# A change to a kernel

A Trainium2 kernel in raw Bass. Each change is traced through the code before it is run; then its result is given, and at the end why.

## The inputs

From the reference program:

~~~python
D_MODEL = 1024
BATCH = 1
SEQ = 512
DEPTH = 2
DEC_BATCH = 8
DEC_SEQ = 16
PAST_LEN = 1024
CHUNK = 64
N_META = 16
Q_BLOCK = 128
EPS = 1e-6
MLA_HEADS = 8
QK_NOPE = 64
QK_ROPE = 32
V_HEAD = 64
Q_LORA = 256
KV_LORA = 128
ROPE_THETA = 10000.0
HG_HEADS = 4
HG_DK = 128
HG_DV = 128
D_FF = 2816
CONV_W = 3
MLA_WIDTH = MLA_HEADS * V_HEAD
HG_KW = HG_HEADS * HG_DK
HG_WIDTH = HG_HEADS * HG_DV
MIX_WIDTH = MLA_WIDTH + HG_WIDTH
IN_WIDTH = Q_LORA + KV_LORA + QK_ROPE + 2 * HG_KW + 2 * HG_WIDTH
kernel_name = 'hymba_mla_hgrn2_convglu_stream_step'
_drawn_inputs = setup_inputs
def setup_inputs(seed: int = 0) -> dict:
    key = jax.random.key(seed)
    ks = jax.random.split(key, 26)
    f32 = jnp.float32
    def nrm(k, shape, scale=1.0):
        return jax.random.normal(k, shape, f32) * scale
    def gain(k, shape):
        return 1.0 + 0.05 * jax.random.normal(k, shape, f32)
    return {
        'x_prompt': nrm(ks[0], (BATCH, SEQ, D_MODEL)),
        'x_sample': nrm(ks[1], (DEC_BATCH, DEC_SEQ, D_MODEL)),
        'cache_kv_latent': nrm(ks[2], (DEPTH, DEC_BATCH, PAST_LEN, KV_LORA)),
        'cache_k_rope': nrm(ks[3], (DEPTH, DEC_BATCH, PAST_LEN, QK_ROPE)),
        'state_hgrn': nrm(ks[4], (DEPTH, DEC_BATCH, HG_HEADS, HG_DK, HG_DV), 0.5),
        'state_ffn_conv': nrm(ks[5], (DEPTH, DEC_BATCH, CONV_W - 1, D_FF)),
        'meta_tokens': nrm(ks[6], (N_META, D_MODEL)),
        'w_in': nrm(ks[7], (DEPTH, D_MODEL, IN_WIDTH), D_MODEL ** -0.5),
        'norm_mix_pre': gain(ks[8], (DEPTH, D_MODEL)),
        'norm_mix_post': gain(ks[9], (DEPTH, D_MODEL)),
        'q_norm': gain(ks[10], (DEPTH, Q_LORA)),
        'kv_norm': gain(ks[11], (DEPTH, KV_LORA)),
        'w_uq': nrm(ks[12], (DEPTH, Q_LORA, MLA_HEADS * (QK_NOPE + QK_ROPE)), Q_LORA ** -0.5),
        'w_uk': nrm(ks[13], (DEPTH, KV_LORA, MLA_HEADS, QK_NOPE), KV_LORA ** -0.5),
        'w_uv': nrm(ks[14], (DEPTH, KV_LORA, MLA_HEADS, V_HEAD), KV_LORA ** -0.5),
        'hg_lower_bounds': 1.0 + 0.1 * jax.random.normal(ks[15], (DEPTH, HG_KW), f32),
        'hg_out_norm': gain(ks[16], (DEPTH, HG_DV)),
        'w_out': nrm(ks[17], (DEPTH, MIX_WIDTH, D_MODEL), MIX_WIDTH ** -0.5),
        'norm_ffn_pre': gain(ks[18], (DEPTH, D_MODEL)),
        'norm_ffn_post': gain(ks[19], (DEPTH, D_MODEL)),
        'w_ffn_up': nrm(ks[20], (DEPTH, D_MODEL, 2 * D_FF), D_MODEL ** -0.5),
        'ffn_conv_w': nrm(ks[21], (DEPTH, CONV_W, D_FF), CONV_W ** -0.5),
        'ffn_conv_b': nrm(ks[22], (DEPTH, D_FF), 0.01),
        'w_ffn_down': nrm(ks[23], (DEPTH, D_FF, D_MODEL), D_FF ** -0.5),
        'final_norm': gain(ks[24], (D_MODEL,)),
    }
def setup_inputs(seed=0):
    import zlib
    import numpy as np
    out = dict(_drawn_inputs(seed))
    spreads = {}
    factors = {'q_norm': 4.356, 'ffn_conv_b': 6.862}
    for name, (base, spread) in spreads.items():
        noise = np.random.default_rng([zlib.crc32(name.encode()), seed]).standard_normal(out[name].shape)
        drawn = base * np.exp(spread * noise) if base else spread * noise
        out[name] = __import__('jax').numpy.asarray(drawn.astype(out[name].dtype))
    for name, factor in factors.items():
        out[name] = (out[name] * factor).astype(out[name].dtype)
    return out
~~~

## The kernel

This version passes the check below. Parts that the changes do not touch are left out, as marked.

~~~python
from contextlib import ExitStack
import numpy as np
import concourse.bass as bass
from concourse import mybir
F32 = mybir.dt.float32
F32R = mybir.dt.float32r
U8 = mybir.dt.uint8
BF16 = mybir.dt.bfloat16
ALU = mybir.AluOpType
ACT = mybir.ActivationFunctionType
AX_X = mybir.AxisListType.X
P = 128
D = 1024
KD = D // P
DEPTH = 2
META = 16
SEQ = 512
DB, DT = 8, 16
SAMP = DB * DT
PT = META + SEQ
T = PT + SAMP
HALF = T // 2
# ... lines 23 to 25 left out
HM, NOPE, ROPE, VH = 8, 64, 32, 64
QL, KL = 256, 128
HG = 4
FF = 2816
KF = FF // P
FH = KF // 2
# ... lines 32 to 38 left out
N_IN, N_UQ, N_OUT, N_UP, N_DOWN = 20, 2, KD, 2 * FH, FH
PIECES = N_IN + N_UQ + N_OUT + 2 * (N_UP + N_DOWN)
P_UQ = N_IN
# ... lines 42 to 44 left out
RAW, SPL = 2, 3
T_HG = 0
T_LAT = T_HG + 4 * HG
T_UQ = T_LAT + 4
Q_ORDER = [0, 1, 2, 3, 6, 7, 5, 4]
T_UK = T_UQ + HM
T_OUT = T_UK + HM // 2
T_UP = [T_OUT + KD, T_OUT + KD + 2 * FH + KD]
T_DOWN = [t + 2 * FH for t in T_UP]
TILES = T_DOWN[1] + KD
# ... lines 55 to 57 left out
def build(nc, a):
    ctx = ExitStack()
    sems = {}
    def sb(stack, name, shape, dt=F32):
        return stack.enter_context(nc.sbuf_tensor(name, shape, dt))
    with ctx:
        def S(name):
            if name not in sems:
                sems[name] = ctx.enter_context(nc.semaphore(name))
            return sems[name]
        X = sb(ctx, "X", [P, KD, T])
        Y = sb(ctx, "Y", [P, KD, T])
        Hh = sb(ctx, "Hh", [P, KD, T], F32R)
        Hl = sb(ctx, "Hl", [P, KD, T], F32R)
# ... lines 72 to 89 left out
        R = sb(ctx, "R", [P, T])
# ... lines 91 to 93 left out
        kvn = sb(mix, "kvn", [P, T])
        kpe = sb(mix, "kpe", [P, T])
        ob = sb(mix, "ob", [P, HG, T])
        wA = sb(mix, "wA", [P, 1024])
# ... lines 98 to 102 left out
        DE = sb(hg, "DE", [P, 2, T])
# ... lines 104 to 108 left out
        dec = sb(hg, "dec", [P, DB])
        hg.close()
        att = ExitStack()
# ... lines 112 to 119 stand in the diff
        v_meta = R[0:META, 128:128 + HM * VH]
        pt_meta = acc[0:META, 0:SEQ]
        p_mm = acc[0:META, SEQ:SEQ + P]
        pt_mm = Pp_[0:META, 1872:2000]
# ... lines 124 to 134 stand in the diff
        ntok = cpe[0:DT, 1, :]
        def qpe(b, x=0):
            return (acc, R)[b // 4][64 + 32 * x:96 + 32 * x, P * (b % 4):P * (b % 4) + P]
        sa.close()
# ... lines 139 to 148 left out
        def pb(name):
            return ctx.enter_context(nc.psum_tensor(name, [P, 1024], F32))
        G = [pb("G0"), pb("G1")]
# ... lines 152 to 158 stand in the diff
            return ap.rearrange("p (a n) -> p a n", n=n)
        def samples(ap, w=DT):
            return ap.rearrange("p (b t) -> p b t", t=w)
        NORM_SQ = [0, 1, 1, 1, 2, 1, 1, KD, 0, KD]
        N_NORM = len(NORM_SQ)
        N_MIXPRE, N_CQ, N_CKV, N_MIXPOST, N_FFNPRE, N_FFNPOST = 0, 4, 5, 7, 8, 9
        N_HG = [1, 2, 3, 6]
# ... lines 166 to 177 left out
        def sq_free(c):
            return adder[c - 2]
        LV = len(LEVELS)
        SPLITS = 4 * KD + 2
        def slot_use(tt):
            return tt // 2 + 1
        def stored(p):
            return p + 4 if p < T_LAT else p - T_LAT if p < N_IN else p
        def piece_end(g):
            l, p = divmod(g, PIECES)
            if p < N_IN:
                return "tile", l * TILES + p + 1
# ... lines 190 to 193 left out
            for hf in range(2):
                if P_UP[hf] <= p < P_DOWN[hf]:
                    return "tile", l * TILES + T_UP[hf] + p - P_UP[hf] + 1
                if P_DOWN[hf] <= p < P_DOWN[hf] + N_DOWN:
                    i = p - P_DOWN[hf]
                    if i == N_DOWN - 1:
                        return "tile", l * TILES + T_DOWN[hf] + KD
                    return "w_mid", (2 * l + hf) * (N_DOWN - 1) + i + 1
        def down_ends(hf):
# ... lines 203 to 209 stand in the diff
            if h % 2 == 0:
                return Pp_[:, (0, 144, 416, 816)[j]:(0, 144, 416, 816)[j] + n]
# ... lines 212 to 240 left out
        def _(sp):
# ... lines 242 to 272 left out
            for k in range(KD):
                sp.wait_ge(S("y_scaled"), k + 1)
                sp.dma_start(a["o_y"][k, :, cols_of(0)], Y[:, k, cols_of(0)]).then_inc(S("out"), 16)
            for i in range(KD // 2):
                sp.wait_ge(S("y_scaled"), KD + i + 1)
                sp.dma_start(a["o_y"][i, :, cols_of(1)], Y[:, i, cols_of(1)]).then_inc(S("out"), 16)
                sp.wait_ge(S("y_out"), i + 1)
                sp.dma_start(a["o_y"][KD // 2 + i, :, cols_of(1)], Y[:, KD // 2 + i, cols_of(1)]).then_inc(S("out"), 16)
        @block.gpsimd
        def _(pool):
            pool.memset(zero[:, :], 0.0).then_inc(S("zero"), 1)
            pool.wait_ge(S("zero"), 1)
            def decay_state(l, h):
                n = l * HG + h
                pool.wait_ge(S("dec"), n + 1)
                pool.wait_ge(S("o"), n + 1)
                s3 = S0[:, h % 2, :].rearrange("p (b v) -> p b v", b=DB)
                pool.tensor_tensor(s3, s3, dec[:, :].rearrange("p (b a) -> p b a", a=1).broadcast_to([P, DB, P]),
                                   ALU.mult).then_inc(S("s0_decayed"), 1)
            def add_rotated(l, i):
                tt, h = l * TILES + T_UQ + i, Q_ORDER[i]
                pool.wait_ge(S(f"evac{tt % 2}"), slot_use(tt))
                pool.tensor_tensor(Y[64:96, h, :], Y[64:96, h, :], tmp[64:96, i % 2, :], ALU.add)\
                    .then_inc(S("rotated"), 1)
                pool.wait_ge(S("rotated"), l * HM + i + 1)
            def split_out(l, heads):
                pool.wait_ge(S("tile"), l * TILES + T_UQ)
                for h in heads:
                    n = l * HG + h
                    pool.wait_ge(S("ob"), n + 1)
                    pool.tensor_tensor(Hh[:, 4 + h, :], ob[:, h, :], zero[:, 0:1].broadcast_to([P, T]), ALU.add)\
                        .then_inc(S("ob_hi"), 1)
# ... lines 305 to 314 stand in the diff
            for l in range(DEPTH):
                for h in range(HG):
# ... lines 317 to 323 left out
                for i in range(4):
                    x, r = i // 2, i % 2
                    if l or i:
                        pool.wait_ge(S("qpe"), 4 * l + i)
                    pool.tensor_copy((acc, R)[x][64 + 32 * r:96 + 32 * r, 0:512].rearrange("p (b h t) -> p h b t", h=HM, t=DT),
                                           Y[64:96, :, PT + 64 * x:PT + 64 * x + 64].rearrange("p h (b t) -> p h b t", t=DT))\
                        .then_inc(S("qpe"), 1)
                pool.wait_ge(S("qpe"), 4 * l + 4)
# ... lines 332 to 334 left out
        def _(pe):
            def mm(out, lhsT, rhs, start=True, stop=True):
                return pe.matmul(out, lhsT, rhs, start=start, stop=stop, skip_group_check=True)
# ... lines 338 to 340 left out
            def norm_sum(n, ps):
                sem, c = adder[squares(n + 1) - 1]
                pe.wait_ge(S(sem), c)
                mm(bank(ps, 1), ones[:, :], acc[:, cols_of(1)]).then_inc(S("ssum"), 1)
            def norm_sum_a(done, ps):
                pe.wait_ge(S("acc_a"), done)
                mm(bank(ps, 0), ones[:, :], acc[:, cols_of(0)]).then_inc(S("ssum_a"), 1)
            def square_half(i, x, k):
                pe.wait_ge(S("sqh"), 2 * KD * i + KD * x + k + 1)
                mm(bank(WA, x), ones[:, :], sq[:, k % 2, cols_of(x)], k == 0, k == KD - 1).then_inc(S("sqh_summed"), 1)
            def square_sum(n, k, ps=WA):
                c = squares(n) + k
                if k == 0:
                    pe.wait_ge(S("rstd"), n)
                pe.wait_ge(S("sq"), c + 1)
                for x in range(2):
                    m = mm(ps[:, 512 * x:512 * x + HALF], ones[:, :], sq[:, c % 2, HALF * x:HALF * x + HALF],
# ... lines 358 to 368 stand in the diff
                    tile_free(tt)
                for i in range(lo, hi):
# ... lines 371 to 375 left out
                    last = i == len(chunks) - 1
                    for x in range(2):
                        o = bank(PS(tt), x)
                        cs = slice(HALF * x, HALF * x + HALF)
# ... lines 380 to 391 left out
            def half_tile(tt, chunks, rh, rl, x, part, done):
                for i in range(*part):
# ... lines 394 to 396 left out
                    o, last = bank(PS(tt), x), i == len(chunks) - 1
# ... lines 398 to 433 left out
            def level(l, h, lv):
# ... lines 435 to 450 left out
                for j in range(4):
                    cs = slice(META + P * j, META + P * j + P)
# ... lines 453 to 466 left out
            def turns(l, h):
                n = l * HG + h
                tv = l * TILES + T_HG + 4 * h
                pe.wait_ge(S(f"evac{tv % 2}"), slot_use(tv))
                pe.wait_ge(S("A_taken"), (n + 1) * LV)
                to_tokens(WA, hv(h)).then_inc(S("v_turned"), 1)
                pe.wait_ge(S("kG"), n + 1)
                pe.wait_ge(S("rstd"), l * N_NORM + N_HG[h])
                to_tokens(WB, hk(h)).then_inc(S("k_turned"), 1)
            def state_sums(l, h):
                n = l * HG + h
                pe.wait_ge(S("tok"), 2 * (n + 1))
                def sample_pair(r):
                    rows, c = slice(32 * r, 32 * r + 32), 512 * (r % 2) + 256 * (r // 2)
# ... lines 481 to 485 left out
                mm(WA[:, 512:512 + P], ktok[0:META, 640:640 + P], vtok[0:META, 640:640 + P]).then_inc(S("dS"), 1)
# ... lines 487 to 489 left out
            def head_out(l, h):
# ... lines 491 to 500 left out
                for b in range(DB):
                    e = mm(WA[:, 640 + DT * b:640 + DT * b + DT], S0[:, h % 2, P * b:P * b + P],
                           hq(h)[:, PT + DT * b:PT + DT * b + DT], False, b == DB - 1)
                e.then_inc(S("o"), 1)
# ... lines 505 to 515 stand in the diff
                            w = min(n, c + 512)
                            e = mm(ps[:, c:w], Y[0:100, h, META + P * j:META + P * j + P], KT[0:100, h, c:w])
                    e.then_inc(S("scores"), 1)
            def meta_turn(l):
# ... lines 520 to 536 stand in the diff
                    tr(WB[:, 512 + P * (j - 1):512 + P * j], Pp(h, j)[:, META + P:META + 2 * P])
# ... lines 538 to 550 stand in the diff
                mm(o, v_meta[:, VH * h:VH * h + VH], pt_meta, False, True).then_inc(S("oa"), 1)
            def sample_scores(l, b, part=None):
                if part != 1:
# ... lines 554 to 556 left out
                    else:
                        pe.wait_ge(S("exp"), (l + 1) * NU)
                ps = (WA, G[0])[b % 2]
                xs = range(2) if part is None else (part,)
                for x in xs:
                    mm(ps[:, 512 * x:512 * x + 512], ql[:, P * b:P * b + P], ckT[:, b % 2, 512 * x:512 * x + 512], True, False)
                for x in xs:
# ... lines 564 to 578 stand in the diff
                    pe.wait_ge(S("Pt"), (l + 1) * NU)
                for x in range(2):
                    if b:
                        pe.wait_ge(S("s_Pt"), 3 * (l * DB + b - 1) + x + 1)
                    for c in range(4):
                        e = tr(G[1][:, 512 * x + P * c:512 * x + P * c + P],
                               Ps[:, b % 2, P * (4 * x + c):P * (4 * x + c) + P])
                    e.then_inc(S("s_turned"), 1)
                if b:
                    pe.wait_ge(S("s_Pt"), 3 * (l * DB + b))
                tr(WB[0:DT, 0:P], Ps[:, b % 2, PAST:PAST + DT]).then_inc(S("s_turned"), 1)
            def sample_out(l, b):
                pe.wait_ge(S("s_Pt"), 3 * (l * DB + b + 1))
                pe.wait_ge(S(f"ct_in{b % 2}"), 16 * (l * DB // 2 + b // 2 + 1))
                o = WB[:, 512:512 + P]
                if b:
                    pe.wait_ge(S("ol_taken"), l * DB + b)
                mm(o, ntok[:, P * b:P * b + P], Pts[0:DT, 8 * P:9 * P], True, False)
                for c in range(PC):
                    e = mm(o, ctok[:, b % 2, P * c:P * c + P], Pts[:, P * c:P * c + P], False, c == PC - 1)
                e.then_inc(S("s_oa"), 1)
            for l in range(DEPTH):
                g0, t0, n0 = l * PIECES, l * TILES, l * N_NORM
# ... lines 602 to 605 left out
                pe.wait_ge(S("rstd"), n0 + N_MIXPRE + 1)
# ... lines 607 to 610 left out
                def queries(i):
                    g, h = g0 + P_UQ + i // 4, Q_ORDER[i]
                    tile(t0 + T_UQ + i, [(g, 256 * (h % 4) + k * P, k) for k in range(2)], cqh, cql,
                         lambda k: pe.wait_ge(S("hl"), l * SPLITS + 2 * KD + 2))
# ... lines 615 to 653 left out
                    head_out(l, h)
                    fill(h, 14)
# ... lines 656 to 707 stand in the diff
                        sample_scores(l, 0)
                    prompt_out(l, h - 1)
# ... lines 710 to 722 stand in the diff
                        out_tile(0, (0, 4))
                pe.wait_ge(S("ol_taken"), (l + 1) * DB)
                for h in range(HM):
                    e = mm(WA[0:VH, P * h:P * h + P], wA[:, 512 + VH * h:512 + VH * h + VH], OL[:, h, :])
# ... lines 727 to 738 left out
                for hf in range(2):
                    for i in range(2 * FH):
                        if not hf and i == 3:
                            pe.wait_ge(S("rstd"), n0 + N_FFNPRE + 1)
# ... lines 743 to 756 left out
        def _(act):
            count, last = {}, []
            def did(ins, name, at=None):
                count[name] = at or count.get(name, 0) + 1
                last[:] = [name]
                ins.then_inc(S(name), 1)
            def prev():
                if last:
                    act.wait_ge(S(last[0]), count[last[0]])
            def f(*args, **kw):
                prev()
                return act.activation(*args, **kw)
            def step(ins):
                did(ins, "act")
# ... lines 771 to 783 left out
            def rstd(n, ps, width, dst):
# ... lines 785 to 817 left out
            def evac(tt, ins):
                did(ins, f"evac{tt % 2}", slot_use(tt))
            def w_high(l, p):
                g = l * PIECES + p
                if g >= DEPTH * PIECES:
                    return
                act.wait_ge(S(f"w_in{g % RAW}"), 16 * (g // RAW + 1))
                if g >= SPL:
                    act.wait_ge(S(piece_end(g - SPL)[0]), piece_end(g - SPL)[1])
                did(f(whi[:, g % SPL, :], wraw[:, g % RAW, :], ACT.Copy), "w_hi")
            for l in range(DEPTH):
                t0, n0 = l * TILES, l * N_NORM
# ... lines 830 to 880 left out
                for h in range(HG):
                    n, end = l * HG + h, h + 1 == HG
# ... lines 883 to 923 left out
                    did(f(ktok[0:META, 640:768], WB[0:META, 640:768], ACT.Copy), "tok")
                    if not end:
                        exp_level(h + 1, 0)
                    else:
# ... lines 928 to 933 stand in the diff
                        act.wait_ge(S(sq_free(c)[0]), sq_free(c)[1])
                    did(f(sq[:, c % 2, META:PT], WA[:, 0:512], ACT.Square), "act")
                    did(f(sq[:, c % 2, 0:META], WA[:, 512:512 + META], ACT.Square), "act")
# ... lines 937 to 973 stand in the diff
                    if b >= 2:
                        act.wait_ge(S("s_turned"), 3 * (l * DB + b - 1))
                    step(f(Ps[:, sl, 0:PAST], (WA, G[0])[sl][:, :], ACT.Exp,
# ... lines 977 to 987 stand in the diff
                for b in range(2):
                    act.dma_start(ckT[:, b, :], a["ckT"][l, b]).then_inc(S(f"ck_in{b}"), 16)
# ... lines 990 to 996 stand in the diff
                        sample_exp(0)
# ... lines 998 to 1008 stand in the diff
                    if b >= 1:
# ... lines 1010 to 1148 left out
        def _(dve):
            count, last = {}, []
            def did(ins, name, at=None, by=1):
                count[name] = at or count.get(name, 0) + by
                last[:] = [name]
                ins.then_inc(S(name), by)
# ... lines 1155 to 1162 left out
            tt_, ts, stt, cp = (op(k) for k in (dve.tensor_tensor, dve.tensor_scalar, dve.scalar_tensor_tensor,
                                                dve.tensor_copy))
            scan, fill, keep, rmax, rsum, recip, mark = (op(k) for k in (
                dve.tensor_tensor_scan, dve.memset, dve.copy_predicated, dve.reduce_max, dve.reduce_sum,
                dve.reciprocal, dve.engine_nop))
            def step(ins):
                did(ins, "dve")
            def evac(tt, ins):
                did(ins, f"evac{tt % 2}", slot_use(tt))
# ... lines 1172 to 1197 left out
            def rotate(tt, dst, scale=1.0, slot=0):
                ps = G[tt % 2]
# ... lines 1200 to 1218 left out
            def w_low(l, p):
                g = l * PIECES + p
                if g < DEPTH * PIECES:
                    dve.wait_ge(S("w_hi"), g + 1)
                    did(tt_(wlo[:, g % SPL, :], wraw[:, g % RAW, :], whi[:, g % SPL, :], ALU.subtract), "w_split")
# ... lines 1224 to 1256 left out
            for l in range(DEPTH):
                t0, n0 = l * TILES, l * N_NORM
# ... lines 1259 to 1307 left out
                def queries(i):
                    h = Q_ORDER[i]
                    dve.wait_ge(S("q_nope"), l * HM + i + 1)
                    if i >= 2:
                        dve.wait_ge(S("rotated"), l * HM + i - 1)
                    rotate(t0 + T_UQ + i, Y[64:96, h, :], SCALE, i % 2)
# ... lines 1314 to 1319 left out
                def finish(h):
                    dve.wait_ge(S("rstd"), n0 + N_HG[h] + 1)
                    did(tt_(ob[:, h, :], ob[:, h, :], R2[:, :], ALU.mult), "ob")
                    did(mark(), "R2_used")
# ... lines 1324 to 1340 left out
                for h in range(HG):
                    n, end = l * HG + h, h + 1 == HG
# ... lines 1343 to 1345 left out
                    for i in range(1, LV - 1):
# ... lines 1347 to 1367 left out
                        if i == 4 and end:
                            dve.wait_ge(S("rstd"), n0 + N_CQ + 1)
# ... lines 1370 to 1376 left out
                    if end:
                        dve.wait_ge(S("rstd"), n0 + N_CKV + 1)
# ... lines 1379 to 1412 left out
                    dve.wait_ge(S("sq"), c + 1)
                    gt = gate[:, h % 2, :]
# ... lines 1415 to 1483 stand in the diff
                    step(rmax(m[:, 0:1], (WA, G[0])[b % 2][:, :], AX_X, negate=True))
                    did(tt_(m[:, 3:4], m[:, 0:1], m_new[:, b:b + 1], ALU.min), "s_max")
# ... lines 1486 to 1490 left out
                    did(ts(Ps[:, b % 2, :], Ps[:, b % 2, :], m[:, 7:8], None, ALU.mult), "s_probs")
                def take_sample(b):
# ... lines 1493 to 1498 stand in the diff
                    if b < DB:
                        sample_max(b)
# ... lines 1501 to 1505 left out
                for par in range(2):
                    rows = slice(64 * par, 64 * par + 64)
# ... lines 1508 to 1540 left out
                dve.wait_ge(S("rstd"), n0 + N_MIXPOST + 1)
                dve.wait_ge(S(f"evac{(t0 + T_OUT + KD - 1) % 2}"), slot_use(t0 + T_OUT + KD - 1))
# ... lines 1543 to 1555 left out
                for hf in range(2):
                    for i in range(FH + 1):
# ... lines 1558 to 1564 left out
                        if i < FH:
# ... lines 1566 to 1570 left out
                            ps = PS(tt)
# ... lines 1572 to 1734 left out
def kernel(**inputs):
# ... lines 1736 to 1745 left out
    kv, kpe, conv = r["o_kv"], r["o_kpe"], r["o_conv"]
    conv = conv.transpose(0, 2, 1, 3).reshape(DEPTH, FF, 2 + DB * 2)
    sst = r["o_sst"].reshape(DEPTH, HG, P, DB, P).transpose(0, 3, 1, 2, 4)
    def rows(v):
# ... lines 1750 to 1756 left out
~~~

## The check

Each version is built for the chip and then run in the instruction-level simulator with its race detector on. The run must end, and the outputs must be finite and agree with the reference within bounds. A version can fail by a data race, a semaphore race, a deadlock, NaN or inf, wrong values, a read of memory that it has not written, or a refusal by the build. The simulator fills memory that was never written with NaN and refuses most reads of bytes that still belong to an earlier tile.

## Change 1, to the kernel above

~~~diff
--- before.py
+++ after.py
@@ -112,8 +112,8 @@
         ckT = sb(att, "ckT", [P, 2, PAST])
         cpe = sb(att, "cpe", [P, 2, PAST])
         pr = ExitStack()
+        vt = sb(pr, "vt", [P, 4, HM * VH])
         KT = sb(pr, "KT", [P, HM, PT])
-        vt = sb(pr, "vt", [P, 4, HM * VH])
         Pp_ = sb(pr, "Pp", [P, 2096])
         Pt = sq[:, :, :].rearrange("p a n -> p (a n)")
         mx = sb(pr, "mx", [P, 8, 4])
@@ -124,11 +124,11 @@
         mxm = R[0:META, 0:3 * HM].rearrange("p (a h) -> p a h", a=3)
         pr.close()
         sa = ExitStack()
+        Pts = sb(sa, "Pts", [P, 9 * P])
+        OL = sb(sa, "OL", [P, HM, SAMP])
         ms = sb(sa, "ms", [P, 2, 8])
         ctok = sb(sa, "ctok", [P, 2, PAST])
         Ps = sb(sa, "Ps", [P, 2, PAST + DT])
-        Pts = sb(sa, "Pts", [P, 9 * P])
-        OL = sb(sa, "OL", [P, HM, SAMP])
         s_new = Y[:, 0, PT:T]
         m_new = Y[:, 1, PT:PT + DB]
         ql = tmp[:, :, :].rearrange("p a n -> p (a n)")[:, 0:DB * HM * DT]
@@ -152,7 +152,8 @@
         WA, WB = pb("WA"), pb("WB")
         def PS(tt):
             i = tt % TILES
-            return WB if i in (2, T_OUT + KD - 3, T_UP[0] + 2) else WA if i in (3, T_UP[0] + 3) else G[tt % 2]
+            return WB if i in (2, T_OUT + KD - 3, T_UP[0] + 2) else WA if i in (3, T_UK, T_UP[0] + 3) else \
+                G[1] if T_UK + 1 < i < T_OUT else G[0] if i == T_UK + 1 else G[tt % 2]
         def halves(ps, n=HALF, p0=0, p1=P):
             return ps[p0:p1, :].rearrange("p (a n) -> p a n", a=2)[:, :, 0:n]
         def two(ap, n=HALF):
@@ -203,7 +204,7 @@
             ends = [((8 * i + 7, 0), (0, i)) for i in range(N_DOWN - 1 - 2 * hf)]
             ends += [((FH * n + FH - 1, 1), (n, None)) for n in range(KD - 2 * hf)]
             return [e for _, e in sorted(ends)]
-        UNITS = [(0, -1)] + [(h, j) for h in range(HM) for j in range(4)]
+        UNITS = [(h, j) for h in range(HM) for j in range(4)]
         NU = len(UNITS)
         def Pp(h, j):
             n, flat = unit_keys(j), tmp[:, :, :].rearrange("p a n -> p (a n)")
@@ -305,10 +306,10 @@
                     pool.wait_ge(S("ob_hi"), n + 1)
                     pool.tensor_tensor(Hl[:, 4 + h, :], ob[:, h, :], Hh[:, 4 + h, :], ALU.subtract).then_inc(S("ob_split"), 1)
             def normalize(l):
-                for u in range(1, NU):
+                for u in range(NU):
                     h, j = UNITS[u]
                     n = unit_keys(j)
-                    pool.wait_ge(S("inv_sum"), l * (NU - 1) + u)
+                    pool.wait_ge(S("inv_sum"), l * NU + u + 1)
                     pp = Pp(h, j)
                     pool.tensor_tensor(pp, pp, mx[:, 4 * (h % 2) + j, 2:3].broadcast_to([P, n]), ALU.mult)\
                         .then_inc(S("probs"), 1)
@@ -358,11 +359,11 @@
                            k == 0, k == NORM_SQ[n % N_NORM] - 1)
                 m.then_inc(S("sq_summed"), 1)
             def tile_free(tt):
-                last = tt - 2
-                while last >= 0 and PS(last) is not G[tt % 2]:
-                    last -= 2
-                if last >= 0 and PS(tt) is G[tt % 2]:
-                    pe.wait_ge(S(f"evac{tt % 2}"), slot_use(last))
+                last = tt - 1
+                while last >= 0 and PS(last) is not PS(tt):
+                    last -= 1
+                if last >= 0 and (PS(tt) is G[0] or PS(tt) is G[1]):
+                    pe.wait_ge(S(f"evac{last % 2}"), slot_use(last))
             def tile(tt, chunks, rh, rl, ready=None, part=None, after=None):
                 lo, hi = part or (0, len(chunks))
                 if lo == 0:
@@ -505,11 +506,11 @@
             def meta_scores(l):
                 for h in range(HM):
                     e = mm(G[0][0:META, 512 + META * h:512 + META * h + META], Y[0:100, h, 0:META], KT[0:100, h, 0:META])
-                e.then_inc(S("scores"), 1)
+                e.then_inc(S("meta_scores"), 1)
             def prompt_scores(l, h):
                 for group in ((0, 1), (3, 2)):
                     if h:
-                        pe.wait_ge(S("exp"), l * NU + 1 + 4 * (h - 1) + max(group) + 1)
+                        pe.wait_ge(S("exp"), l * NU + 4 * (h - 1) + max(group) + 1)
                     for j in group:
                         n, ps = unit_keys(j), P_scores(j)
                         for c in range(0, n, 512):
@@ -520,17 +521,19 @@
                 pe.wait_ge(S("probs_meta"), l + 1)
                 for h in range(HM):
                     e = tr(G[0][0:META, 512 + META * h:512 + META * h + META], p_mm[:, META * h:META * h + META])
-                e.then_inc(S("turned"), 1)
+                e.then_inc(S("meta_turned"), 1)
             def meta_out(l):
-                pe.wait_ge(S("Pt"), l * NU + 1)
+                pe.wait_ge(S("meta_Pt"), l + 1)
                 for h in range(HM):
                     e = mm(G[0][0:VH, 640 + META * h:640 + META * h + META], v_meta[:, VH * h:VH * h + VH],
                            pt_mm[:, META * h:META * h + META])
-                e.then_inc(S("oa"), 1)
+                e.then_inc(S("meta_oa"), 1)
             def prompt_turn(l, h):
-                pe.wait_ge(S("Pt"), l * NU + 1 + 4 * h if h else l * NU)
+                pe.wait_ge(S("Pt"), l * NU + 4 * h)
+                if 2 <= h < 6:
+                    pe.wait_ge(S("new_taken"), l * DB // 2 + h - 1)
                 for j in range(4):
-                    pe.wait_ge(S("probs"), l * (NU - 1) + 4 * h + j + 1)
+                    pe.wait_ge(S("probs"), l * NU + 4 * h + j + 1)
                     e = tr(WB[:, P * j:P * j + P], Pp(h, j)[:, META:META + P])
                 e.then_inc(S("turned"), 1)
                 for j in range(1, 4):
@@ -538,13 +541,21 @@
                 tr(WB[:, 896:1024], Pp(h, 3)[:, META + 3 * P:META + 4 * P]).then_inc(S("turned"), 1)
                 for j in range(2, 4):
                     e = tr(G[1][:, P * (j - 2):P * (j - 1)], Pp(h, j)[:, META + 2 * P:META + 3 * P])
+                if 1 <= h < 5:
+                    for b in (2 * h - 2, 2 * h - 1):
+                        cs, new = slice(PT + DT * b, PT + DT * b + DT), G[1][:, 256 + DT * (b % 2):256 + DT * (b % 2) + DT]
+                        mm(new, ql[:, P * b:P * b + P], kvn[:, cs], True, False)
+                        e = mm(new, qpe(b), kpe[64:96, cs], False, True)
                 e.then_inc(S("turned"), 1)
                 for j in range(4):
                     e = tr(G[1][0:META, 512 + P * j:512 + P * j + P], Pp(h, j)[:, 0:META])
                 e.then_inc(S("turned"), 1)
             def prompt_out(l, h):
-                pe.wait_ge(S("Pt"), l * NU + 1 + 4 * (h + 1))
-                pe.wait_ge(S("oa_taken"), l * (HM + 1) + 1 + h)
+                pe.wait_ge(S("Pt"), l * NU + 4 * (h + 1))
+                if h:
+                    pe.wait_ge(S("oa_taken"), l * HM + h)
+                else:
+                    pe.wait_ge(S("meta_taken"), l + 1)
                 o = G[0][0:VH, 512:1024]
                 for c in range(4):
                     mm(o[:, P * c:SEQ], vt[:, c, VH * h:VH * h + VH], Pt[:, P_OUT_AT[c]:P_OUT_AT[c] + SEQ - P * c], c == 0, False)
@@ -564,15 +575,6 @@
                     e = mm(ps[:, 512 * x:512 * x + 512], qpe(b, x), cpe[64 + 32 * x:96 + 32 * x, b % 2, 0:512], False, True)
                 if part != 0:
                     e.then_inc(S("s_scores"), 1)
-            def new_scores(l):
-                pe.wait_ge(S("ql"), l + 1)
-                pe.wait_ge(S("qpe"), 4 * (l + 1))
-                for b in range(DB):
-                    cs = slice(PT + DT * b, PT + DT * b + DT)
-                    new = G[1][:, DT * b:DT * b + DT]
-                    mm(new, ql[:, P * b:P * b + P], kvn[:, cs], True, False)
-                    e = mm(new, qpe(b), kpe[64:96, cs], False, True)
-                e.then_inc(S("new_scores"), 1)
             def sample_turn(l, b):
                 pe.wait_ge(S("s_probs"), l * DB + b + 1)
                 if not b:
@@ -656,52 +658,69 @@
                 fill(HG - 1, 15)
                 pe.wait_ge(S("wA_in"), 16 * (l + 1))
                 pe.wait_ge(S("kvn"), l + 1)
-                for p in range(HM // 2):
+                def keys(p):
                     tt = t0 + T_UK + p
                     tile_free(tt)
                     for x in range(2):
-                        e = mm(G[tt % 2][:, 512 * x:512 * x + PT // 2], wA[:, P * p:P * p + P],
+                        e = mm(PS(tt)[:, 512 * x:512 * x + PT // 2], wA[:, P * p:P * p + P],
                                kvn[:, PT // 2 * x:PT // 2 * x + PT // 2])
                     e.then_inc(S("tile"), 1)
+                def keys_taken(p):
+                    tt = t0 + T_UK + p
+                    pe.wait_ge(S(f"evac{tt % 2}"), slot_use(tt))
+                def values(i):
+                    cs = slice(META + P * i, META + P * i + P) if i < 4 else slice(0, META)
+                    if i == 0:
+                        pe.wait_ge(S("rstd"), n0 + N_HG[HG - 1] + 1)
+                    elif i >= 2:
+                        pe.wait_ge(S("vt"), 5 * l + i - 1)
+                    c = 512 * (i % 2)
+                    mm(WB[0:P if i < 4 else META, c:c + 512], kvn[:, cs], wA[:, 512:1024]).then_inc(S("values"), 1)
+                pe.wait_ge(S("o_taken"), l * HG + HG)
+                keys(0)
+                keys(1)
                 pe.wait_ge(S("s0_new"), l * HG + HG)
                 square_sum(n0 + N_HG[HG - 1], 0, WB)
-                pe.wait_ge(S("o_taken"), l * HG + HG)
+                keys(2)
                 pe.wait_ge(S("maskrows"), 48 * (l + 1))
+                keys_taken(0)
+                keys_taken(1)
+                prompt_scores(l, 0)
+                values(0)
+                values(1)
+                keys(3)
+                values(2)
+                values(3)
+                prompt_scores(l, 1)
                 pe.wait_ge(S("rotated"), HM * (l + 1))
                 pe.wait_ge(S("q_nope"), HM * (l + 1))
-                tile_free(t0 + T_OUT)
+                keys_taken(2)
+                keys_taken(3)
+                meta_scores(l)
+                values(4)
+                pe.wait_ge(S("wB_in"), 16 * (l + 1))
                 tile_free(t0 + T_OUT + 1)
-                meta_scores(l)
-                prompt_scores(l, 0)
-                for i in range(5):
-                    cs = slice(META + P * i, META + P * i + P) if i < 4 else slice(0, META)
-                    if i == 2:
-                        pe.wait_ge(S("rstd"), n0 + N_HG[HG - 1] + 1)
-                    if i == 4:
-                        pe.wait_ge(S("vt"), 5 * l + 1)
-                    ps, c = ((G[1], 0), (G[1], 512), (WB, 0), (WB, 512), (G[1], 0))[i]
-                    mm(ps[0:P if i < 4 else META, c:c + 512], kvn[:, cs], wA[:, 512:1024]).then_inc(S("values"), 1)
-                pe.wait_ge(S("wB_in"), 16 * (l + 1))
-                pe.wait_ge(S("vt"), 5 * l + 4)
+                for h in range(HM):
+                    e = mm(G[1][:, P * h:P * h + P], cpe[0:NOPE, 0, P * h:P * h + P], Y[0:NOPE, h, PT:T])
+                e.then_inc(S("ql_ps"), 1)
+                pe.wait_ge(S("vt"), 5 * (l + 1))
                 for b in range(DB):
                     e = tr(WB[0:DT, P * b:P * b + P], kvn[:, PT + DT * b:PT + DT * b + DT])
                 e.then_inc(S("ql_ps"), 1)
-                pe.wait_ge(S("vt"), 5 * (l + 1))
-                for h in range(HM):
-                    e = mm(G[1][:, P * h:P * h + P], cpe[0:NOPE, 0, P * h:P * h + P], Y[0:NOPE, h, PT:T])
-                e.then_inc(S("ql_ps"), 1)
-                prompt_scores(l, 1)
-                meta_turn(l)
-                new_scores(l)
                 def out_tile(n, part=None):
                     tile(t0 + T_OUT + n, [(g0 + P_OUT + n, k * P, k) for k in (4, 5, 6, 7, 0, 1, 2, 3)], Hh, Hl,
                          lambda k: pe.wait_ge(S("oas_taken"), l + 1) if k < 4 else pe.wait_ge(S("ob_split"), HG * (l + 1)),
                          part)
                 pe.wait_ge(S("ntok"), l + 1)
-                pe.wait_ge(S("new_taken"), l + 1)
+                pe.wait_ge(S("ql"), l + 1)
                 prompt_turn(l, 0)
+                meta_turn(l)
+                prompt_scores(l, 2)
                 meta_out(l)
-                for h in range(1, HM):
+                pe.wait_ge(S("qpe"), 4 * (l + 1))
+                prompt_turn(l, 1)
+                prompt_out(l, 0)
+                for h in range(2, HM):
                     if h + 1 < HM:
                         prompt_scores(l, h + 1)
                     else:
@@ -710,13 +729,13 @@
                     prompt_turn(l, h)
                 sample_scores(l, 1, 0)
                 prompt_out(l, HM - 1)
-                pe.wait_ge(S("oa_taken"), (l + 1) * (HM + 1))
+                sample_turn(l, 0)
+                pe.wait_ge(S("oa_taken"), (l + 1) * HM)
                 sample_scores(l, 1, 1)
-                for b in range(1, DB + 2):
-                    if 2 <= b < DB:
+                for b in range(2, DB + 2):
+                    if b < DB:
                         sample_scores(l, b)
-                    if b >= 2:
-                        sample_out(l, b - 2)
+                    sample_out(l, b - 2)
                     if b < DB + 1:
                         sample_turn(l, b - 1)
                     if b == DB:
@@ -928,6 +947,11 @@
                         q_nope(4)
                         q_nope(5)
                     act.wait_ge(S("o"), n + 1)
+                    if end:
+                        act.dma_start(KT[64:96, :, :], kpe[64:96, 0:PT].rearrange("p (a n) -> p a n", a=1)
+                                      .broadcast_to([ROPE, HM, PT])).then_inc(S("maskrows"), 16)
+                        act.dma_start(KT[96:100, :, :], a["krows"]).then_inc(S("maskrows"), 16)
+                        act.dma_start(Y[96:100, :, :], a["qrows"]).then_inc(S("maskrows"), 16)
                     act.dma_start(a["o_pst"][l, h], st[:, 4, :]).then_inc(S("pst_out"), 16)
                     c = squares(n0 + N_HG[h])
                     if c >= 2:
@@ -937,37 +961,36 @@
                     did(f(sq[:, c % 2, PT:T], WA[:, 640:640 + SAMP], ACT.Square), "sq")
                 q_nope(6)
                 q_nope(7)
-                w_high(l, SPL + P_UQ + 1)
-                act.wait_ge(S("dec"), l * HG + HG)
-                act.dma_start(KT[64:96, :, :], kpe[64:96, 0:PT].rearrange("p (a n) -> p a n", a=1)
-                              .broadcast_to([ROPE, HM, PT])).then_inc(S("maskrows"), 16)
-                act.dma_start(KT[96:100, :, :], a["krows"]).then_inc(S("maskrows"), 16)
-                act.dma_start(Y[96:100, :, :], a["qrows"]).then_inc(S("maskrows"), 16)
+                def take_keys(p):
+                    tt = t0 + T_UK + p
+                    act.wait_ge(S("tile"), tt + 1)
+                    did(f(two(KT[0:64, 2 * p, :], PT // 2), halves(PS(tt), PT // 2, 0, 64), ACT.Copy), "act")
+                    evac(tt, f(two(KT[0:64, 2 * p + 1, :], PT // 2), halves(PS(tt), PT // 2, 64, P), ACT.Copy))
+                take_keys(0)
+                take_keys(1)
                 act.wait_ge(S("o_taken"), l * HG + HG)
                 act.dma_start(cpe[0:NOPE, 0, :], a["wB"][l]).then_inc(S("wB_in"), 16)
-                for p in range(HM // 2):
-                    tt = t0 + T_UK + p
-                    act.wait_ge(S("tile"), tt + 1)
-                    did(f(two(KT[0:64, 2 * p, :], PT // 2), halves(G[tt % 2], PT // 2, 0, 64), ACT.Copy), "act")
-                    evac(tt, f(two(KT[0:64, 2 * p + 1, :], PT // 2), halves(G[tt % 2], PT // 2, 64, P), ACT.Copy))
                 normed(HG - 1)
                 act.dma_start(a["o_kv"][l], kvn[:, :]).then_inc(S("out"), 16)
                 act.dma_start(a["o_kpe"][l], kpe[64:96, :]).then_inc(S("out"), 16)
+                take_keys(2)
                 def exp_units(h):
                     for j in range(4):
-                        act.wait_ge(S("max"), l * NU + 1 + 4 * h + (2 if j < 2 else 4))
+                        act.wait_ge(S("max"), l * NU + 4 * h + (2 if j < 2 else 4))
                         if h >= 2:
-                            act.wait_ge(S("turned"), l * NU + 1 + 4 * (h - 1))
+                            act.wait_ge(S("turned"), l * NU + 4 * (h - 1))
                         m = mx[:, 4 * (h % 2) + j, :]
                         did(f(Pp(h, j), P_scores(j), ACT.Exp, bias=m[:, 0:1], accum_out=m[:, 1:2]), "exp")
                 def take_turned(h):
                     for i, (ps, dst) in enumerate(((WB[:, 0:512], Pt[:, 0:512]), (WB[:, 512:1024], Pt[:, 512:1024]),
                                                    (G[1][:, 0:256], Pt[:, 1024:1280]),
                                                    (G[1][0:META, 512:1024], pt_meta))):
-                        act.wait_ge(S("turned"), l * NU + 1 + 4 * h + i + 1)
+                        act.wait_ge(S("turned"), l * NU + 4 * h + i + 1)
                         if h and not i:
-                            act.wait_ge(S("oa"), l * (HM + 1) + 1 + h)
+                            act.wait_ge(S("oa"), l * HM + h)
                         did(f(dst, ps, ACT.Copy), "Pt")
+                        if 1 <= h < 5 and i == 2:
+                            did(f(s_new[:, 2 * DT * (h - 1):2 * DT * h], G[1][:, 256:256 + 2 * DT], ACT.Copy), "new_taken")
                 def sample_exp(b):
                     sl = b % 2
                     act.wait_ge(S("s_max"), l * DB + b + 1)
@@ -977,11 +1000,17 @@
                            bias=ms[:, sl, 3:4], accum_out=ms[:, sl, 4:5]))
                     did(f(Ps[:, sl, PAST:PAST + DT], s_new[:, DT * b:DT * b + DT], ACT.Exp,
                           bias=ms[:, sl, 3:4], accum_out=ms[:, sl, 5:6]), "s_exp")
-                act.wait_ge(S("max"), l * NU + 1)
-                did(f(p_mm, p_mm, ACT.Exp), "exp")
                 exp_units(0)
-                act.wait_ge(S("ql_ps"), 2 * l + 1)
+                take_keys(3)
+                w_high(l, SPL + P_UQ + 1)
+                exp_units(1)
+                act.wait_ge(S("meta_max"), l + 1)
+                did(f(p_mm, p_mm, ACT.Exp), "meta_exp")
+                act.wait_ge(S("ql_ps"), 2 * l + 2)
                 did(f(ntok, WB[0:DT, :], ACT.Copy), "ntok")
+                take_turned(0)
+                act.wait_ge(S("meta_turned"), l + 1)
+                did(f(pt_mm, G[0][0:META, 512:512 + P], ACT.Copy), "meta_Pt")
                 act.wait_ge(S("pst_out"), 16 * HG * (l + 1))
                 act.wait_ge(S("sst_out0"), 16 * 2 * (l + 1))
                 act.wait_ge(S("sst_out1"), 16 * 2 * (l + 1))
@@ -990,7 +1019,7 @@
                     for x in range(2):
                         act.dma_start(cpe[64 + 32 * x:96 + 32 * x, b, 0:512], a["cpe"][l, b][:, 512 * x:512 * x + 512])\
                             .then_inc(S(f"ck_in{b}"), 16)
-                for h in range(HM):
+                for h in range(1, HM):
                     if h + 1 < HM:
                         exp_units(h + 1)
                     else:
@@ -998,11 +1027,8 @@
                     if h + 2 == HM:
                         for b in range(2):
                             act.dma_start(ctok[:, b, :], a["ctok"][l, b]).then_inc(S(f"ct_in{b}"), 16)
-                    if not h:
-                        act.wait_ge(S("turned"), l * NU + 1)
-                        did(f(pt_mm, G[0][0:META, 512:512 + P], ACT.Copy), "Pt")
                     take_turned(h)
-                act.wait_ge(S("oa"), (l + 1) * (HM + 1))
+                act.wait_ge(S("oa"), (l + 1) * HM)
                 for b in range(1, DB + 1):
                     if b < DB:
                         sample_exp(b)
@@ -1415,69 +1441,69 @@
                     for (p0, p1), (a0, a1) in (((0, 512), (META, PT)), ((512, 512 + META), (0, META))):
                         step(stt(ob[:, h, a0:a1], WA[:, p0:p1], col(l, C_HGN), gt[:, a0:a1], ALU.mult, ALU.mult))
                     did(stt(ob[:, h, PT:T], WA[:, 640:640 + SAMP], col(l, C_HGN), gt[:, PT:T], ALU.mult, ALU.mult), "o_taken")
+                queries(6)
                 new_state(HG - 1)
-                queries(6)
                 queries(7)
-                w_low(l, SPL + P_UQ + 1)
                 def max_units(h):
                     for j in range(4):
-                        dve.wait_ge(S("scores"), l * (2 * HM + 1) + 1 + 2 * h + (1 if j < 2 else 2))
+                        dve.wait_ge(S("scores"), 2 * (l * HM + h) + (1 if j < 2 else 2))
                         did(rmax(mx[:, 4 * (h % 2) + j, 0:1], P_scores(j), AX_X, negate=True), "max")
                 def inverse_sums(h):
                     for j in range(4):
                         m = mx[:, 4 * (h % 2) + j, :]
-                        dve.wait_ge(S("exp"), l * NU + 1 + 4 * h + j + 1)
+                        dve.wait_ge(S("exp"), l * NU + 4 * h + j + 1)
                         did(recip(m[:, 2:3], m[:, 1:2]), "inv_sum")
                 def take_values(i):
                     dve.wait_ge(S("values"), 5 * l + i + 1)
-                    ps, c = ((G[1], 0), (G[1], 512), (WB, 0), (WB, 512), (G[1], 0))[i]
-                    did(cp(vt[:, i, :] if i < 4 else v_meta, ps[0:P if i < 4 else META, c:c + 512]), "vt")
+                    c = 512 * (i % 2)
+                    did(cp(vt[:, i, :] if i < 4 else v_meta, WB[0:P if i < 4 else META, c:c + 512]), "vt")
                 def take_head(h):
-                    dve.wait_ge(S("oa"), l * (HM + 1) + 1 + h + 1)
+                    dve.wait_ge(S("oa"), l * HM + h + 1)
                     o, rows = G[0][0:VH, 512:1024], slice(64 * (h % 2), 64 * (h % 2) + 64)
                     step(cp(Hh[rows, h // 2, META:PT], o))
                     did(tt_(Hl[rows, h // 2, META:PT], o, Hh[rows, h // 2, META:PT], ALU.subtract), "oa_taken")
                 def by_head(ap):
                     return ap.rearrange("p (h a) -> p h a", a=1).broadcast_to([META, HM, META])
                 dve.wait_ge(S("pst_out"), 16 * HG * (l + 1))
-                dve.wait_ge(S("kpe"), l + 1)
-                dve.wait_ge(S("scores"), l * (2 * HM + 1) + 1)
+                max_units(0)
+                take_values(0)
+                take_values(1)
+                inverse_sums(0)
+                take_values(2)
+                take_values(3)
+                finish(HG - 1)
+                w_low(l, SPL + P_UQ + 1)
+                max_units(1)
+                dve.wait_ge(S("meta_scores"), l + 1)
                 s3 = G[0][0:META, 512:512 + P].rearrange("p (h k) -> p h k", h=HM)
                 p3 = p_mm.rearrange("p (h k) -> p h k", h=HM)
                 step(rmax(mxm[:, 0, :], s3, AX_X))
-                did(tt_(p3, s3, by_head(mxm[:, 0, :]), ALU.subtract), "max")
-                max_units(0)
-                take_values(0)
-                take_values(1)
-                finish(HG - 1)
-                dve.wait_ge(S("exp"), l * NU + 1)
+                did(tt_(p3, s3, by_head(mxm[:, 0, :]), ALU.subtract), "meta_max")
+                take_values(4)
+                dve.wait_ge(S("ql_ps"), 2 * l + 1)
+                did(cp(ql.rearrange("p (b h t) -> p h b t", h=HM, t=DT),
+                       G[1][:, :].rearrange("p (h b t) -> p h b t", h=HM, t=DT)), "ql")
+                dve.wait_ge(S("meta_exp"), l + 1)
                 step(rsum(mxm[:, 1, :], p3, AX_X))
                 step(recip(mxm[:, 2, :], mxm[:, 1, :]))
                 did(tt_(p3, p3, by_head(mxm[:, 2, :]), ALU.mult), "probs_meta")
-                take_values(2)
-                take_values(3)
-                take_values(4)
-                inverse_sums(0)
-                dve.wait_ge(S("ql_ps"), 2 * l + 2)
-                dve.wait_ge(S("rotated"), HM * (l + 1))
-                did(cp(ql.rearrange("p (b h t) -> p h b t", h=HM, t=DT),
-                       G[1][:, :].rearrange("p (h b t) -> p h b t", h=HM, t=DT)), "ql")
-                max_units(1)
-                dve.wait_ge(S("new_scores"), l + 1)
-                step(cp(s_new, G[1][:, 0:P]))
-                did(rmax(m_new, G[1][:, 0:P].rearrange("p (b t) -> p b t", t=DT), AX_X, negate=True), "new_taken")
                 inverse_sums(1)
-                dve.wait_ge(S("oa"), l * (HM + 1) + 1)
+                max_units(2)
+                dve.wait_ge(S("meta_oa"), l + 1)
                 for par in range(2):
                     rows = slice(64 * par, 64 * par + 64)
                     o4 = G[0][0:VH, 640:640 + P].rearrange("p (g a t) -> p a g t", g=4, a=2)[:, par, :, :]
                     step(cp(Hh[rows, 0:4, 0:META], o4))
-                    did(tt_(Hl[rows, 0:4, 0:META], o4, Hh[rows, 0:4, 0:META], ALU.subtract), "oa_taken" if par else "dve")
-                for h in range(2, HM):
+                    did(tt_(Hl[rows, 0:4, 0:META], o4, Hh[rows, 0:4, 0:META], ALU.subtract), "meta_taken" if par else "dve")
+                inverse_sums(2)
+                take_head(0)
+                for h in range(3, HM):
                     max_units(h)
                     inverse_sums(h)
                     take_head(h - 2)
-                take_head(HM - 2)
+                    if h == 6:
+                        dve.wait_ge(S("new_taken"), (l + 1) * DB // 2)
+                        step(rmax(m_new, s_new.rearrange("p (b t) -> p b t", t=DT), AX_X, negate=True))
                 def sample_max(b):
                     m = ms[:, b % 2, :]
                     dve.wait_ge(S("s_scores"), l * DB + b + 1)
@@ -1493,6 +1519,7 @@
                     dve.wait_ge(S("s_oa"), l * DB + b + 1)
                     did(cp(OL[:, :, DT * b:DT * b + DT], WB[:, 512:512 + P].rearrange("p (h t) -> p h t", h=HM)), "ol_taken")
                 sample_max(0)
+                take_head(HM - 2)
                 sample_norm(0)
                 take_head(HM - 1)
                 for b in range(1, DB + 2):
~~~

### Trace

1. Hunks in order.
- `vt` now precedes `KT`; `Pts` and `OL` now precede `ms`, `ctok`, `Ps`.
- `PS`: tile 28 (`T_UK`) goes to `WA`, 29 to `G[0]`, 30 and 31 to `G[1]`.
- `UNITS` loses the meta unit, so `NU` goes 33 to 32; `normalize` recounts `inv_sum`.
- `tile_free` finds the last tile in the same PSUM tensor and waits on that tile's own `evac` parity.
- Meta work gets `meta_scores`, `meta_max`, `meta_exp`, `meta_turned`, `meta_Pt`, `meta_oa`, `meta_taken`.
- `new_scores` is dissolved into `prompt_turn`, h=1..4, `G[1]` columns 256:288; ACT copies to `s_new` and counts `new_taken`.
- PE: `keys`, `values`, `prompt_scores` are interleaved; `values` uses `WB` only; `ql` precedes the `ntok` transposes; `sample_turn(l, 0)` comes earlier.
- ACT: `maskrows` DMAs move after the last `o`; `take_keys(0)` and `(1)` follow `q_nope(7)`; `w_high` moves.
- DVE: `queries(6)` before `new_state(3)`; `w_low` moves; values, maxima and meta steps are reordered; `m_new` is computed at h=6.

2. Constants. `T_LAT`=16, `T_UQ`=20, `T_UK`=28, `T_OUT`=32. With `FH`=11, `T_UP`=[40,70], `T_DOWN`=[62,92], `TILES`=100. `TILES` is even, so parity repeats per layer. `slot_use(26)`=14, `slot_use(27)`=14, `slot_use(28)`=15, `slot_use(29)`=15 in layer 0.

3. Space reuse. In `sa`, relative to the start of `pr`: `Pts` 0..4608, `OL` ..8704, `ms` ..8768, `ctok` ..16960, `Ps` ..25280. In `pr`: `vt` 0..8192, `KT` ..25088, `Pp_` from 25088. Could `Pts` overwrite `vt` while `prompt_out(7)` reads it? `sample_turn(l, 0)` follows `prompt_out(l, HM - 1)` on PE, and matmuls complete in program order. `Ps` reaches 192 bytes into `Pp_`, but slot 1 is filled in `sample_exp(1)`, after the `oa` wait. `ctok` covers `KT` heads 0 to 4 only and its DMA issues at h=6. No conflict shows here.

4. `new_taken`. Each layer adds 4 (h=1..4). `prompt_turn(l, 2)` waits `l * DB // 2 + 1`, which is 1 then 5; h=5 waits 4 then 8. DVE waits 4 and 8 before `m_new`. For h=1, `G[1]` columns 256:288 were last the `ql` product, taken before `ql`, which PE awaits before `prompt_turn(l, 0)`. Both samples of a pair fit: 256+16 and 272+16. `qpe` is awaited at `4 * (l + 1)` before `prompt_turn(l, 1)`. Counts agree.

5. Unit counts. `exp` now gives 32 per layer; `prompt_scores(l, 1)` waits `l*32 + 2`, then `+4`. `turned` is four per head, 32 per layer, and ACT waits `l*32+4*h+i+1`. `scores` is two per head, and DVE waits `2*(l*HM+h)+1` or `+2`. `oa` is eight per layer. These close.

6. `WA` for tile 28. `tile_free(28)` waits for nothing because `PS(tt)` is neither `G[0]` nor `G[1]`. PE waits `o_taken` at `l * HG + HG` just before `keys(0)`; DVE gives that after waiting for `sq`, so ACT's squares from `WA` are done as well. The data in `WA` is safe.

7. That exemption also removes an edge. Before, tile 28 lived in `G[0]` and `tile_free(28)` waited `evac0 >= 14`, the evacuation of tile 26. Question: what now orders ACT's evacuation of tile 28 after DVE's evacuation of tile 26? Both increment `evac0`. Tile 26 is query index 6, rotated by DVE: `rotate(t0 + T_UQ + i, ...)`, and pool's `add_rotated` waits on `evac{tt % 2}` for it after the rotation result. Tile 28 is evacuated in `take_keys(0)` by ACT.

8. Running layer 0. After tile 24, `evac0`=13. DVE gives `o_taken`=4, then starts `queries(6)`. PE sees `o_taken`, runs `keys(0)` into `WA` and raises `tile`. ACT finishes `q_nope(6)`, `q_nope(7)`, waits `tile >= 29`, performs its two copies and increments `evac0`. DVE's increment for tile 26 comes at the other engine's pace. DVE waits for ACT's `q_nope`, but no printed line makes ACT wait for DVE's rotation. The old `w_high` between them, now moved, would have waited only for a tile matmul.

9. The wait that suffers: `keys(1)` calls `tile_free(29)`. Its loop passes 28 (`WA`) and 27 (`G[1]`) and stops at 26 (`G[0]`), so it waits `evac0 >= slot_use(26)` = 14. From 13, either DVE's increment for 26 or ACT's for 28 reaches 14. If ACT's arrives first, PE writes `G[0]` while DVE may still rotate tile 26. Pool's `evac0 >= 14` in `add_rotated` for i=6 can be satisfied the same way.

10. Same question for `evac1`. Tile 27 is evacuated by DVE in `queries(7)`, now behind `new_state(HG - 1)`. Tile 29 is evacuated by ACT in `take_keys(1)`. `keys(2)` waits `evac1 >= slot_use(27)` = 14. Between `keys(1)` and `keys(2)` PE waits only `s0_new`, which DVE gives before `queries(7)`. ACT can take tile 29 while DVE is in `new_state(3)`, so ACT's increment can be the fourteenth. PE would then overwrite `G[1]` before tile 27's rope rows are read. This is even more exposed than step 9.

11. Could the left-out `q_nope` or `rotate` lines close this? `rotate` waits on `q_nope`, so a wait by `q_nope(6)` for its own rotation would be circular. A wait in `q_nope(7)` on rotation 6 cannot be excluded, but it would not cover tile 27, whose rotation itself waits for `q_nope(7)`. ACT has nothing printed between `q_nope(7)` and `take_keys(1)` that waits for DVE's evacuation of 27.

12. Remaining places. `keys(3)` in `G[1]` waits on tile 30's `evac0` count 16, given after ACT's earlier 28. `values(2)` waits `vt >= 1`, matching `WB` bank 0. `ql` reuses `G[1]` after `tile_free(33)` finds tile 31. `maskrows` drops its `dec` wait; whether the new `KT` offset meets `dec` depends on left-out sizes.

13. Weighing. Values and counts look consistent, so a lucky run would be right. The fault in steps 9 and 10 exists structurally: one counter receives increments from two unordered engines, and waits for the earlier one can be met by the later. The ambiguous wait precedes the PSUM overwrite that it permits, so a semaphore race is the forecast, with a data race in `G[0]` or `G[1]` as its consequence.

Verdict before the run: it fails with a semaphore race (chance of passing: 12 in 100).

### Result

The version failed with a data race.

~~~text
RaceCondition: Single-core race (core 0)
WRITE(KT) without proper synchronization with prior op READ(DE) which is DVE instruction #333, but this WRITE is only synchronized with DVE instructions through #332. The current op is SDMA packets on HWDGE queue of Activation (qActDynamicHW) engines 0,1,2,3,4,5,6,7,8,9,10,11,12,13,14,15 (#20 on engine 0).
Prior Instruction I-18910 : DVE TensorCopy wait:S[state]>=20 out=[dt.float32@dec_set:[[8, 128], [1, 8]]] in=[dt.float32@DE_set+1199:[[1312, 128], [16, 8]]]  update:S[dec]++1
Current Instruction I-15021 : ACT DMACopy wait:S[o]>=4 out=[dt.float32@KT_set+270336:[[4224, 32], [528, 8], [1, 528]]] in=[dt.float32@kpe_set+41984:[[656, 32], [0, 8], [1, 528]]] queue=qActDynamicHW mode=Copy oob_is_err=True cce_op=AluOpType.bypass single_packet=False ant_dge_precooked=False  update:S[maskrows]+=16
~~~

## Trying a fix

Step 12 noticed the dropped `dec` wait. `o` >= 4 orders the `KT` write through DVE #332, not #333, the copy reading `DE` and raising `dec`. Restoring that wait keeps the hoist. Steps 9 and 10 name another lost order: `take_keys` must wait for DVE's `evac` of tile `tt - 2`.

~~~diff
--- before.py
+++ after.py
@@ -949,4 +949,5 @@
                     act.wait_ge(S("o"), n + 1)
                     if end:
+                        act.wait_ge(S("dec"), l * HG + HG)
                         act.dma_start(KT[64:96, :, :], kpe[64:96, 0:PT].rearrange("p (a n) -> p a n", a=1)
                                       .broadcast_to([ROPE, HM, PT])).then_inc(S("maskrows"), 16)
@@ -965,4 +966,5 @@
                     tt = t0 + T_UK + p
                     act.wait_ge(S("tile"), tt + 1)
+                    act.wait_ge(S(f"evac{tt % 2}"), slot_use(tt) - 1)
                     did(f(two(KT[0:64, 2 * p, :], PT // 2), halves(PS(tt), PT // 2, 0, 64), ACT.Copy), "act")
                     evac(tt, f(two(KT[0:64, 2 * p + 1, :], PT // 2), halves(PS(tt), PT // 2, 64, P), ACT.Copy))
~~~

The fourth `dec` increment of a layer now precedes the `KT` DMAs; the copy likely needs nothing later from ACT. In layer 0 `take_keys(0)` and `take_keys(1)` wait for 14, raised by tiles 26 and 27, so later increments cannot satisfy the earlier waits. Neither wait appears circular, since both `q_nope` calls come first. The larger risk is that `KT`, now 8192 bytes higher, also meets a left-out tensor still read by another engine or DMA. Chance of passing: 62 in 100.

The patched version failed with a data race.

~~~text
RaceCondition: Single-core race (core 0)
WRITE(tmp) without proper synchronization with prior op READ(tmp) which is Pool instruction #18, but this WRITE is only synchronized with Pool instructions through #16.
Prior Instruction I-591 :  PL TensorTensor wait:S[evac1]>=14 out=[dt.float32@Y_set+338496:[[5248, 32], [1, 656]]] in=[dt.float32@Y_set+338496:[[5248, 32], [1, 656]], dt.float32@tmp_set+84624:[[1312, 32], [1, 656]]] op=AluOpType.add  update:S[rotated]++1
Current Instruction I-15095 : ACT Activation wait:S[exp]>=5 out=[dt.float32@tmp_set+1024:[[1312, 128], [1, 272]], dt.float32@mx_set+21:[[32, 128], [1, 1]]] in=[dt.float32@G0_set+144:[[1024, 128], [1, 272]], dt.float32@mx_set+20:[[32, 128], [1, 1]], 1, 0] func=ActivationFunctionType.Exp  update:S[exp]++1
~~~

### A second try, on top of the first

The first race is gone and one that it hid now shows. Pool #18 is `add_rotated` for i=7: it reads `tmp[64:96, 1, :]`, flat columns 656 to 1311. The ACT write is unit (1, 1), waiting for its fifth `exp` predecessor, into flat columns 1024 to 1295. Before the change `exp_units(1)` followed the copy into `ntok`; its `ql_ps` wait came after PE's wait for `rotated`. Moving `exp_units(1)` in front removed that order, and PE's `rotated` wait now follows `prompt_scores(l, 1)`. ACT needs the layer's eight `rotated` increments before it overwrites `tmp`. Before `exp_units(1)` serves all four units and keeps the early scores. The `ql` copy remains ordered through PE's `rotated` wait and `ql_ps`.

~~~diff
--- before.py
+++ after.py
@@ -1006,4 +1006,5 @@
                 take_keys(3)
                 w_high(l, SPL + P_UQ + 1)
+                act.wait_ge(S("rotated"), HM * (l + 1))
                 exp_units(1)
                 act.wait_ge(S("meta_max"), l + 1)
~~~

The eighth `rotated` increment of a layer marks the end of Pool's last read of `tmp`, so the write at column 1024 follows it. DVE's tile 27 rotation already precedes `take_keys(1)`, and `exp_units(0)` and `normed(HG - 1)` still run earlier, so Pool should reach the increment without a circular wait. The remaining risks are a left-out Pool order and another reuse hazard in the later attention units, since the simulator stops at its first report. Chance of passing: 66 in 100.

The patched version passed the check.

The last run confirms that no race remains to report; the patched version was not run on a chip. Both reported races are cured. No run tested the `evac` wait alone. For p = 2 and 3, tile `tt - 2` is ACT's own, not "DVE's". "Pool's last read of `tmp`" is false: `normalize` reads `Pp(1, 1)` later. Separate key counters would also mend `evac`.

## Why change 1 failed

`o` comes from PE, and nothing orders its fourth increment after DVE's copy out of `DE`, which waits for `state`. Before change 1 the deleted `act.wait_ge(S("dec"), l * HG + HG)` protected the DMAs, since `att` and `pr` take bytes over after `hg.close()`.

The second fault breaks the same rule: memory is free only after the last reader of its old contents, Pool here.

The rule comes from the messages and the code. A chip can be harmed too (not run): the Trainium skill's architecture page says that engines run in parallel and synchronize only through semaphores, so `dec` could be taken from key rows.

The trace in hindsight. Step 12 stopped short. It noted that "`maskrows` drops its `dec` wait", then left open whether `KT` meets `dec`. The semaphore also certifies that its producer has finished reading its source. Step 3 compared `pr` with `sa` and never with the closed `hg`, where `DE` is declared. The cue was the deleted wait directly ahead of three DMAs, two of them into `KT`, whose bytes are reused. That deserved first rank as a data race.

No step asked what `exp_units(1)` lost by moving ahead of the `ql_ps` wait. Its unit (1, 1) goes into `tmp`, which Pool's `add_rotated` may still be reading, and step 1 does not list the move.

Step 13 and the verdict forecast a semaphore race over `evac`; the runs reported data races on `KT` and `tmp`. The counts in steps 6 to 9 hold. Step 8 is wrong that the old `w_high` would have waited only for a tile matmul: it also waits for `w_in`, a DMA's semaphore, which does not order DVE's rotation either. Step 10 is wrong that PE waits only for `s0_new` between `keys(1)` and `keys(2)`: `square_sum` also waits for `rstd` and `sq`. ACT raises that `sq` before `q_nope(6)`, and nothing printed ties either wait to tile 27's rotation.

The `evac` fault is likely real, though no run reported it. An increment that a wait did not count is safe when it is ordered after the wait or after the increments counted. ACT's evacuation of tile 28 was ordered after neither. In the patched version ACT waits for tile 26's or 27's evacuation first, so its own increment comes after the ones counted.

To carry over. When a change moves a write into reused memory and deletes or passes a wait ahead of it, find which reads and writes of the earlier contents that semaphore certified, its producer's source operands and other engines' accesses ordered before its increment included. Then check that the order which remains covers all of them.
